# A change to a kernel

A Trainium2 kernel in raw Bass. Each change is traced through the code before it is run; then its result is given, and at the end why.

## The inputs

From the reference program:

~~~python
D_MODEL = 2048
BATCH = 1
SEQ = 256
DEPTH = 1
CHUNK = 64
Q_BLOCK = 128
SB_HEADS = 8
SB_HEAD_DIM = 128
D_SB = SB_HEADS * SB_HEAD_DIM
D_CONV = D_MODEL // 2
CONV_WIDTH = 31
D_FF = 4 * D_MODEL
EPS = 1e-6
IN_SPLITS = (D_SB, D_SB, D_SB, D_CONV, D_CONV, D_MODEL, D_MODEL)
D_IN = sum(IN_SPLITS)
MEM_LEN = 256
RMS_EPS = 1e-6
DN_HEAD_DIM = 128
DN_WIDTH = D_MODEL // 2
DN_HEADS = DN_WIDTH // DN_HEAD_DIM
DN_CONV = 4
DN_CHUNK = 64
RW_HEAD_DIM = 64
RW_WIDTH = D_MODEL - DN_WIDTH
RW_HEADS = RW_WIDTH // RW_HEAD_DIM
RW_DECAY_LORA = 64
RW_AAA_LORA = 64
RW_GATE_LORA = 128
RW_GN_EPS = 64e-5
DN_COLS = 4 * DN_WIDTH + 2 * DN_HEADS
RW_COLS = 3 * RW_WIDTH + RW_DECAY_LORA + RW_AAA_LORA + RW_GATE_LORA
IN_COLS = DN_COLS + RW_COLS
XA_HEADS = 4
XA_HEAD_DIM = 128
XA_WIDTH = XA_HEADS * XA_HEAD_DIM
FFN_HIDDEN = 4 * D_MODEL
_drawn_inputs = setup_inputs
def setup_inputs(seed=0):
    out = dict(first_inputs(seed))
    for name, value in second_inputs(seed + 1).items():
        if name != "x":
            out[name + "_2"] = value
    return out
def setup_inputs(seed=0):
    import zlib
    import numpy as np
    out = dict(_drawn_inputs(seed))
    spreads = {}
    factors = {'g_conv_ln': 3.865,
     'b_conv_ln': 4.654,
     'g_post_mix': 3.362,
     'g_pre_mlp': 3.772,
     'g_post_mlp': 4.06,
     'mix_norm_w_2': 4.854,
     'dn_norm_w_2': 64.0,
     'rw_w2_2': 64.0,
     'rw_a0_2': 5.393,
     'rw_a2_2': 5.964,
     'rw_k_k_2': 64.0,
     'rw_k_a_2': 8.0,
     'rw_ln_w_2': 175.908,
     'rw_ln_b_2': 200.0,
     'xa_norm_w_2': 42.911,
     'mem_norm_w_2': 43.053,
     'ffn_norm_w_2': 35.328,
     'final_norm_w_2': 21.082}
    for name, (base, spread) in spreads.items():
        noise = np.random.default_rng([zlib.crc32(name.encode()), seed]).standard_normal(out[name].shape)
        drawn = base * np.exp(spread * noise) if base else spread * noise
        out[name] = jnp.asarray(drawn.astype(out[name].dtype))
    for name, factor in factors.items():
        out[name] = (out[name] * factor).astype(out[name].dtype)
    return out
~~~

## The kernel

This version passes the check below. Parts that the changes do not touch are left out, as marked.

~~~python
from contextlib import ExitStack
import numpy as np
import concourse.bass as bass
from concourse import mybir
F32 = mybir.dt.float32
F32R = mybir.dt.float32r
ALU = mybir.AluOpType
ACT = mybir.ActivationFunctionType
AX = mybir.AxisListType
P = 128
T = 256
D = 2048
DT = D // P
EPS = 1e-6
PAD = 4
COLS = T + PAD
BW = 256
KG = 4
RING = 4
# ... lines 20 to 39 left out
LEVELS = 7
DN_H, RW_H, RW_D = 8, 16, 64
# ... lines 42 to 46 left out
    before = (i[:, None] < i[None, :]).astype(np.float32)
# ... lines 48 to 62 left out
        self.k0, self.x_from, self.bias, self.apart = k0, x_from, bias, apart
# ... lines 64 to 82 left out
    def done(self, ins, name, r=0):
        self.n += 1
        assert self.at(name, r) == self.n, (name, r, self.names[(self.n - 1) % len(self.names)])
        ins.then_inc(self.sem, 1)
    def wait(self, eng, name, r=0):
        eng.wait_ge(self.sem, self.at(name, r))
# ... lines 89 to 92 left out
def build_program(nc, a, out):
    plan = Plan()
    ctx = ExitStack()
    with ctx:
# ... lines 97 to 107 left out
        hi = at("hi", [P, RING, KG, BW], F32R)
        lo = at("lo", [P, RING, KG, BW], F32R)
        half = at("half", [P, 2, T], F32)
        sq = at("sq", [P, 2, T], F32)
# ... lines 112 to 118 left out
        work = at("work", [P, 64, COLS], F32)
# ... lines 120 to 131 left out
        p4 = ctx.enter_context(nc.psum_tensor("p4", [P, 4, 512], F32))
        ps = [p4[:, n] for n in range(4)]
# ... lines 134 to 160 left out
        dve_seq, act_seq = sem("dve_seq"), sem("act_seq")
# ... lines 162 to 168 left out
        masks_in, mem_in = sem("masks_in"), sem("mem_in")
        seq = {"dve": 0, "act": 0}
        def dve_link(ins):
            seq["dve"] += 1
            ins.then_inc(dve_seq, 1)
            nc.vector.wait_ge(dve_seq, seq["dve"])
        def act_link(ins):
            seq["act"] += 1
            ins.then_inc(act_seq, 1)
            nc.scalar.wait_ge(act_seq, seq["act"])
        def run_blocks(eng, n, unroll, body, after=None, each=None):
# ... lines 180 to 203 left out
        def split_hi(act, g, i, v, each=None):
# ... lines 205 to 211 left out
        def take_half(act, g, i, v):
# ... lines 213 to 218 left out
            else:
                for t in range(2):
                    c = g.bias + 2 * (i * g.unroll + v) + t
                    ins = nc.scalar.activation(half[:, t], pg[:, par, t, T:2 * T], ACT.Identity,
                                               bias=vec[:, bass.ds(c, 1)])
                ins.then_inc(half_out, 1)
        def gemm_act(act, g, after=None, follows=None, each=None):
            def block(i, v):
                split_hi(act, g, i, v + 1, each)
                take_half(act, g, i, v)
            run_blocks(act, g.blocks - 1, g.unroll, block, after, each)
            if follows:
                split_hi(act, follows, 0, 0, each)
            n = g.blocks - 1
            take_half(act, g, n // g.unroll, n % g.unroll)
            if after:
                after(n)
        def split_lo(dve, g, i, v, each=None):
# ... lines 237 to 243 left out
        def evacuate(dve, g, i, v):
# ... lines 245 to 266 left out
            nc.vector.tensor_copy(place, sq[:, :, :]).then_inc(rounded, 1)
            dve.wait_ge(rounded, own_sq)
            rest = into[:, bass.ds(tile + 2 * t, 2), T:2 * T]
            nc.vector.tensor_tensor(rest, sq[:, :, :], place.bitcast(F32), ALU.subtract).then_inc(evacuated, 1)
        def gemm_dve(dve, g, after=None, follows=None, each=None):
            def block(i, v):
                split_lo(dve, g, i, v + 1, each)
                evacuate(dve, g, i, v)
            run_blocks(dve, g.blocks - 1, g.unroll, block, after, each)
            if follows:
                split_lo(dve, follows, 0, 0, each)
            n = g.blocks - 1
            evacuate(dve, g, n // g.unroll, n % g.unroll)
            if after:
                after(n)
        def gemm_pe(pe, g, after=None, x_tiles=None, of=None, each=None):
            def block(i, v, waits=False):
                par = (g.b0 + v) % 2
                pe.wait_ge(evacuated, g.b0 + i * g.unroll + v + 1)
                for j in range(g.groups):
                    slot, turn, s = g.slab(i, v, j)
                    pe.wait_ge(lo_ready, s + 1 + RING)
                    if waits and of:
                        pe.wait_ge(evacuated, of.b0 + KG // 2 * (j + 1) + 2)
                    elif waits:
                        pe.wait_ge(x_ready, x_tiles + KG * (j + 1))
                    for t in range(2):
                        c = t * g.apart
                        for k in range(KG):
                            kk = g.x_from + j * KG + k
                            nc.tensor.matmul(pg[:, par, t, :], lhsT=hi[:, slot, k, c:c + P], rhs=g.x[:, kk, :],
                                             start=(j == 0 and k == 0), stop=False)
                            ins = nc.tensor.matmul(pg[:, par, t, 0:T], lhsT=lo[:, slot, k, c:c + P],
                                                   rhs=g.x[:, kk, 0:T], start=False,
                                                   stop=(j == g.groups - 1 and k == KG - 1))
                    ins.then_inc(slab_used, 1)
                    if each:
                        each()
            if x_tiles is not None or of:
                for v in range(g.unroll):
                    block(0, v, waits=(v == 0))
                    if after:
                        after(v)
                rest = g.blocks - g.unroll
                run_blocks(pe, rest, g.unroll, lambda i, v: block(i + 1, v),
                           (lambda t: after(t + g.unroll)) if after else None)
            else:
                run_blocks(pe, g.blocks, g.unroll, block, after, each)
        def square_tile(act, n, k, src, off, tile0):
            if n or k >= 2:
                act.wait_ge(norm_used, DT * n + k - 1)
            nc.scalar.activation(sq[:, k % 2], src[:, tile0 + k, off:off + T], ACT.Square).then_inc(norm_sq, 1)
        def norm_act(act, n, src, off, tile0, ready, k0=0):
# ... lines 320 to 324 left out
            nc.scalar.activation(rs[:, :], rs[:, :], ACT.Exp, scale=-0.5).then_inc(norm_rs, 1)
# ... lines 326 to 350 left out
        def norm_split_dve(dve, m, x, src, off, tile0, gain, x_tiles):
            for k in range(DT + 1):
                if k < DT:
                    if k >= 2:
                        dve.wait_ge(x_ready, x_tiles + k - 1)
# ... lines 356 to 358 left out
                if k:
                    dve.wait_ge(norm_hi, DT * m + k)
                    nc.vector.tensor_tensor(x[:, k - 1, T:2 * T], half[:, (k - 1) % 2],
                                            x[:, k - 1, 0:T].bitcast(F32), ALU.subtract).then_inc(x_ready, 1)
        def norm_add_dve(dve, n, added, tile0, gain):
            norm_rs_dve(dve, n)
            for k in range(DT + 1):
                if k < DT:
# ... lines 367 to 369 left out
                    nc.vector.scalar_tensor_tensor(out=half[:, k % 2], in0=work[:, tile0 + k, PAD:COLS],
                                                   scalar=gain(k), in1=rs[:, :], op0=ALU.mult,
                                                   op1=ALU.mult).then_inc(dve_seq, 1)
                if k:
                    dve.wait_ge(dve_seq, seq["dve"] - (1 if k < DT else 0))
# ... lines 375 to 394 left out
        both = lambda name: const(name)[:, None, :].to_broadcast([P, 2, P])
        def att_pe(pe, m):
# ... lines 397 to 407 left out
            if m % 2 == 0:
# ... lines 409 to 416 left out
                nc.tensor.transpose(ps[2][:, P:T], v[:, P:T], const("ident")).then_inc(att_vp, 1)
# ... lines 418 to 423 left out
        def att_act(act, m):
            h = m // 2
            if m % 2 == 0 and h > 0:
                act.wait_ge(att_o, h)
                nc.scalar.activation(xb[:, h - 1, 0:T], ps[3][:, 0:T], ACT.Copy).then_inc(att_hi, 1)
            if h >= SB_H:
                return
            if m % 2 == 0:
# ... lines 432 to 439 left out
                nc.scalar.activation(la[:, :], la[:, :], ACT.Ln, bias=1.0).then_inc(att_ln, 1)
            else:
                act.wait_ge(att_t, h + 1)
                nc.scalar.activation(la[:, :], zs[:, :], ACT.Exp).then_inc(att_a, 1)
        def att_dve(dve, m):
            h = m // 2
            if m % 2 == 0 and h > 0:
                dve.wait_ge(att_hi, h)
                nc.vector.tensor_tensor(xb[:, h - 1, T:2 * T], ps[3][:, 0:T], xb[:, h - 1, 0:T].bitcast(F32),
                                        ALU.subtract).then_inc(att_lo, 1)
            if h >= SB_H:
                return
            if m % 2 == 0:
# ... lines 453 to 455 left out
                nc.vector.tensor_scalar(zs[:, :], ps[0][:, 0:3 * P], SB_D ** -0.5, None, ALU.mult).then_inc(att_zs, 1)
# ... lines 457 to 459 left out
                nc.vector.tensor_tensor(diag(la), diag(la), both("before"), ALU.mult).then_inc(att_sp, 1)
# ... lines 461 to 480 left out
        def ln_act(act, m):
            if m == 0:
                act.wait_ge(ln_mid, 1)
                nc.scalar.activation(ln_tmp, conv_y, ACT.Square).then_inc(ln_sq, 1)
            if m == 2:
                act.wait_ge(ln_var, 1)
                act_link(nc.scalar.activation(rs[:, :], ps[1][:, 0:T], ACT.Ln, scale=1.0 / CV, bias=EPS))
                nc.scalar.activation(rs[:, :], rs[:, :], ACT.Exp, scale=-0.5).then_inc(ln_std, 1)
            if m == 3:
                act.wait_ge(ln_y, 1)
                for c in range(8):
                    ins = nc.scalar.activation(work[:, 16 + c, PAD:COLS], work[:, TY + c, PAD:COLS], ACT.Sigmoid,
                                               scale=v1("g_conv_ln", c), bias=v1("b_conv_ln", c))
# ... lines 494 to 497 left out
        def ln_dve(dve, m):
# ... lines 499 to 514 left out
            if m == 6:
                dve.wait_ge(ln_hi, 1)
                nc.vector.tensor_tensor(xb[:, 8:16, T:2 * T], conv_y, xb[:, 8:16, 0:T].bitcast(F32),
                                        ALU.subtract).then_inc(x_ready, 16)
        EPS_C = EPS
        const_eps = lambda x: x
        gates = lambda t0: work[:, t0:t0 + DT, PAD:COLS]
        last = lambda g: g.slab((g.blocks - 1) // g.unroll, (g.blocks - 1) % g.unroll, g.groups - 1)[2] + 1 + RING
        def blocks_out(eng, g):
            eng.wait_ge(evacuated, g.b0 + g.blocks + 2)
# ... lines 525 to 528 left out
        DQ, DK, DV, DZ, RR, RK, RV, RL, RG, GA, GB = 0, 8, 16, 24, 32, 40, 48, 56, 57, 58, 59
        g_dn = Gemm(plan, "dn", w2in, D, 0, 4096, xa, "store", (work, DQ, PAD))
        g_gab = Gemm(plan, "gab", w2in, D, 4096, BW, xa, "store", (work, GA, PAD), apart=DN_H)
        g_rw = Gemm(plan, "rw", w2in, D, 4112, 3328, xa, "store", (work, RR, PAD))
        g_mk = Gemm(plan, "mem_k", a["xa_wk_2"], D, 0, 512, xa, "store", (work, 0, PAD))
# ... lines 534 to 546 left out
        dn_rn = over("dn_rn", [P, 2, 2 * T], "xb", 24576)
        slot = lambda name, n: over(name, [P, 8, P], "xb", 4096 * n)
        dn_at_, dn_n, dn_x, dn_xt, dn_nm, dn_tt, dn_e, dn_v = (
# ... lines 550 to 556 left out
        dn_rr = over("dn_rr", [P, 8, T], "xb", 8192)
        dn_s8 = at("dn_s8", [P, T], F32)
        gt, gc, eg, nbeg = small[:, 0:32], small[:, 32:48], small[:, 48:64], small[:, 64:80]
# ... lines 560 to 564 left out
        rw_nm = over("rw_nm", [P, 8, P], "work", 25344)
# ... lines 566 to 571 left out
        rw_x = over("rw_x", [P, 8, P], "work", 16384)
        rw_xt = over("rw_xt", [P, 8, P], "work", 20480)
        rw_a = over("rw_a", [P, 8, T], "xa", 0)
        rw_kk = over("rw_kk", [P, 8, T], "xa", 8192)
        rw_mat = {n: over("rw_" + n, [P, 8, P], "xa", 16384 + 4096 * i) for i, n in enumerate(("ba", "ka", "br", "kr"))}
# ... lines 577 to 580 left out
        rw_tt = over("rw_tt", [P, 8, P], "xb", 16384 + 8192)
        mem = over("mem", [P, DT, T], "work", 16 * COLS * 4)
        xs = over("xs", [P, 8, T], "work", 16 * COLS * 4)
        xp = over("xp", [P, 8, T], "work", 16 * COLS * 4 + 8192)
# ... lines 585 to 592 stand in the diff
        def inverse_pe(pe, S, r, nm, x, xt, tt):
            for l in range(LEVELS):
                for s_, (n, four) in FOUR.items():
                    S.dve.wait(pe, f"m{l}{s_}", r)
                    if l:
                        S.dve.wait(pe, f"u{l - 1}{s_}", r)
                    for m in range(4):
# ... lines 600 to 605 stand in the diff
                    S.act.wait(pe, f"t{l}{s_}", r)
                    for m in range(4 * n, 4 * n + 4):
                        if l + 1 < LEVELS:
# ... lines 609 to 621 stand in the diff
            for s_, (n, four) in FOUR.items():
                S.dve.done(nc.vector.tensor_tensor(nm[:, four], n_[:, four], mask(0), ALU.mult), f"m0{s_}", r)
            for l in range(LEVELS):
# ... lines 625 to 646 stand in the diff
                                               (("pe", pe), ("dve", dve), ("act", act)))
        dn_acc, dn_sig, dn_silu = sem("dn_acc"), sem("dn_sig"), sem("dn_silu")
        def dn_conv_dve(dve, m):
            if m >= 1:
                pair = slice(2 * (m - 1), 2 * m)
                dve.wait_ge(dn_sig, m)
                if m <= 12:
                    nc.vector.tensor_tensor(work[:, pair, PAD:COLS], work[:, pair, PAD:COLS], dnc[:, pair],
                                            ALU.mult).then_inc(dn_silu, 1)
                else:
                    nc.vector.tensor_tensor(work[:, pair, PAD:COLS], work[:, pair, PAD:COLS],
                                            dnc[:, 2 * (m - 13):2 * (m - 12)], ALU.mult).then_inc(dn_silu, 1)
            if m < 12:
                dve.wait_ge(evacuated, g_dn.b0 + m + 3)
                for j in range(4):
                    for c in (2 * m, 2 * m + 1):
                        x = work[:, c, PAD - 3 + j:PAD - 3 + j + T]
                        if j == 0:
                            ins = nc.vector.tensor_scalar(dnc[:, c], x, v2("dn_conv_w_2", c), None, ALU.mult)
                        else:
                            ins = nc.vector.scalar_tensor_tensor(out=dnc[:, c], in0=x, scalar=v2("dn_conv_w_2", 24 * j + c),
                                                                 in1=dnc[:, c], op0=ALU.mult, op1=ALU.add)
                        if j < 3:
                            seq["dve"] += 1
                            ins.then_inc(dve_seq, 1)
                    if j < 3:
                        dve.wait_ge(dve_seq, seq["dve"])
                ins.then_inc(dn_acc, 1)
        def dn_conv_act(act, m):
            if m < 12:
                act.wait_ge(dn_acc, m + 1)
                pair = slice(2 * m, 2 * m + 2)
                nc.scalar.activation(work[:, pair, PAD:COLS], dnc[:, pair], ACT.Sigmoid).then_inc(dn_sig, 1)
            else:
                act.wait_ge(evacuated, g_dn.b0 + m + 3)
                act.wait_ge(dn_silu, m - 11)
                pair = slice(2 * m, 2 * m + 2)
                nc.scalar.activation(dnc[:, 2 * (m - 12):2 * (m - 11)], work[:, pair, PAD:COLS],
# ... lines 685 to 711 stand in the diff
                L2.dve.done(nc.vector.tensor_tensor(k, k, dn_rn[:, h % 2, T:2 * T], ALU.mult), "done", h)
# ... lines 713 to 743 stand in the diff
                for n, x in enumerate((s8, gb)):
# ... lines 745 to 752 stand in the diff
                  ["e", "eq", "v", "k"] + inv_act + ["v0", "s1", "v1"])
        quad = lambda n: p4[:, n:n + 2, :].rearrange("p a (b c) -> p (a b) c", b=4)
# ... lines 755 to 757 left out
        def dn_pe(pe, r):
            H = 4 * r
# ... lines 760 to 765 stand in the diff
            for n, (hh, c) in enumerate(units):
# ... lines 767 to 782 stand in the diff
            DN.pe.done(ins, "v", r)
            DN.dve.wait(pe, "attn", r)
# ... lines 785 to 808 stand in the diff
                nc.tensor.matmul(o(0), lhsT=dn_v0[:, hh], rhs=dn_at_[:, 2 * hh], start=True, stop=True)
# ... lines 810 to 820 stand in the diff
                ins = nc.scalar.activation(dn_v[:, n], quad(2)[:, n], ACT.Copy, scale=beta)
            DN.act.done(ins, "v", r)
            DN.pe.wait(act, "k", r)
# ... lines 824 to 834 stand in the diff
            for n, (hh, c) in enumerate(units):
                col = gc[:, 8 * c + H + hh:8 * c + H + hh + 1]
                ins = nc.vector.tensor_scalar(dn_e[:, n], quad(0)[:, n], col, 0.0, ALU.subtract, ALU.min)
            DN.dve.done(ins, "min", r)
# ... lines 839 to 866 stand in the diff
            for j in range(8):
# ... lines 868 to 893 stand in the diff
                  ["shift", "lora", "scan", "kkr", "kk", "k", "bonus", "bn", "sc", "rho", "alpha", "beta", "kappa", "t1", "t3"],
                  ["tanh", "w", "a", "sq", "root", "ep", "em", "t0", "t2"])
# ... lines 896 to 900 left out
        def rwp_pe(pe):
# ... lines 902 to 912 left out
            RP.act.wait(pe, "sq")
            RP.pe.done(eight("ones_head", rw_d), "kk")
            RP.dve.wait(pe, "bonus")
            RP.act.wait(pe, "root")
# ... lines 917 to 959 left out
        def rwp_dve(dve):
            blocks_out(dve, g_rw)
            for i, (t0, n) in enumerate(lots):
                if i:
                    dve.wait_ge(dve_seq, seq["dve"])
# ... lines 965 to 970 left out
                if i < 3:
                    seq["dve"] += 1
                    ins.then_inc(dve_seq, 1)
# ... lines 974 to 984 left out
            RP.act.wait(dve, "root")
# ... lines 986 to 1025 left out
        RW = Trio("rw", ["ba", "ka", "br", "kr"] + inv_pe + ["r0", "sa0", "st", "r1", "sa1", "y"],
# ... lines 1027 to 1030 left out
        def rw_pe(pe, r):
            if r:
                RW.dve.wait(pe, "y", r - 1)
            for i, (name, left, right) in enumerate(MATS):
                if name == "br":
                    RW.act.wait(pe, "ba", r)
                if name == "kr":
                    RW.dve.wait(pe, "ka", r)
                base = 2 * (i % 2)
                for hh, c in units:
                    n, j, hb = unit(hh, c), 2 * r + hh // 2, 64 * (hh % 2)
                    L, R = left[hb:hb + 64, j, c * P:(c + 1) * P], right[hb:hb + 64, j, c * P:(c + 1) * P]
                    bank, o = base + n // 4, (n % 4) * P
                    nc.tensor.matmul(p4[0:64, bank, o:o + P], lhsT=L[:, 0:64], rhs=R, start=True, stop=True)
                    ins = nc.tensor.matmul(p4[64:P, bank, o + 64:o + P], lhsT=L[:, 64:P], rhs=R[:, 64:P], start=True,
# ... lines 1046 to 1052 stand in the diff
            vtok = lambda hh, c: rw_vt[:, 2 * r + hh // 2, c, 64 * (hh % 2):64 * (hh % 2) + 64]
            for hh in range(4):
                ins = nc.tensor.matmul(ps[2 * (hh % 2)][:, (hh // 2) * 64:(hh // 2 + 1) * 64], lhsT=ka[:, unit(hh, 0)], rhs=vtok(hh, 0), start=True,
                                       stop=True)
            RW.pe.done(ins, "r0", r)
            RW.act.wait(pe, "r0", r)
            for hh in range(4):
                ins = nc.tensor.matmul(ps[1][:, hh * 64:(hh + 1) * 64], lhsT=rw_xt[:, unit(hh, 0)], rhs=rw_rh[:, head(hh)], start=True,
                                       stop=True)
            RW.pe.done(ins, "sa0", r)
            RW.act.wait(pe, "sa0", r)
# ... lines 1064 to 1069 left out
            RW.act.wait(pe, "st", r)
# ... lines 1071 to 1076 left out
            RW.act.wait(pe, "r1", r)
# ... lines 1078 to 1081 left out
            RW.act.wait(pe, "sa1", r)
# ... lines 1083 to 1091 left out
            RW.pe.done(ins, "y", r)
        def quarter(eng_op, name, base, mask):
            m, q = rw_mat[name], quad(base)
            a1 = eng_op(m[0:64, :, :], q[0:64], mask, slice(0, 64), slice(0, P))
            return eng_op(m[64:P, :, 64:P], q[64:P, :, 64:P], mask, slice(64, P), slice(64, P))
        def rw_act(act, r):
            copy = lambda o, i, *_: nc.scalar.activation(o, i, ACT.Copy)
            RW.pe.wait(act, "ba", r)
# ... lines 1100 to 1106 stand in the diff
                RW.pe.wait(act, name, r)
                if name == "st":
                    for j in range(2):
                        ins = nc.scalar.activation(rw_st[:, j], ps[2][:, 64 * j:64 * j + 64], ACT.Copy,
                                                   scale=fac[:, 2 * r + j:2 * r + j + 1])
                elif scale < 0:
                    ins = nc.scalar.activation(to[:, :, :].rearrange("p (a b) c -> p a b c", a=2),
                                               p4[:, 0:4:2, 0:P].rearrange("p a (b c) -> p a b c", b=2), ACT.Copy, scale=scale)
# ... lines 1115 to 1117 left out
        def rw_dve(dve, r):
# ... lines 1119 to 1124 left out
            RW.pe.wait(dve, "ka", r)
            RW.dve.done(quarter(masked("before"), "ka", 2, None), "ka", r)
            RW.pe.wait(dve, "kr", r)
            RW.dve.done(quarter(masked("incl"), "kr", 2, None), "kr", r)
            RW.act.wait(dve, "br", r)
# ... lines 1130 to 1136 stand in the diff
        RN = Trio("rwn", ["mean", "var", "gate"], ["mid", "rr", "y1", "y2", "y3", "y4", "lo"], ["sq", "root", "hi"])
        def rwn_pe(pe):
            RW.dve.wait(pe, "y", 3)
            RN.pe.done(eight("ones_head", rw_r), "mean")
            RN.act.wait(pe, "sq")
            RN.pe.done(eight("ones_head", rw_d), "var")
            RN.act.wait(pe, "root")
# ... lines 1144 to 1152 left out
            RN.act.done(nc.scalar.activation(rw_a[:, :, :], all4, ACT.Sqrt, scale=1.0 / RW_D, bias=const_eps(64e-5)), "root")
            RN.dve.wait(act, "y4")
            RN.act.done(nc.scalar.activation(xb[:, 8:16, 0:T], rw_r, ACT.Copy), "hi")
        def rwn_dve(dve):
# ... lines 1157 to 1159 left out
            RN.act.wait(dve, "root")
            RN.dve.done(nc.vector.reciprocal(rw_a[:, :, :], rw_a[:, :, :]), "rr")
            RN.dve.wait(dve, "rr")
# ... lines 1163 to 1173 left out
            RN.act.wait(dve, "hi")
# ... lines 1175 to 1209 left out
        def xat_dve(dve):
# ... lines 1211 to 1216 left out
            XA_.dve.done(nc.vector.tensor_reduce(xm[:, 8:16], xs[:, :, :], AX.X, ALU.add), "sum")
            XA_.dve.wait(dve, "sum")
# ... lines 1219 to 1223 left out
            XA_.act.wait(dve, "hi")
# ... lines 1225 to 1228 left out
        def _(sp):
# ... lines 1230 to 1240 left out
        def _(pool):
            pool.wait_ge(x_ready, 48)
            pool.dma_start(masks[:, :, :], a["masks"]).then_inc(masks_in, 16)
            pool.dma_start(al, a["dn_ab"]).then_inc(masks_in, 16)
            blocks_out(pool, g_rw)
            DF.dve.wait(pool, "lo")
            pool.dma_start(rw_lw[0:64, :], a["rw_w2_2"]).then_inc(lora_in, 16)
            pool.dma_start(rw_lw[64:P, :], a["rw_a2_2"]).then_inc(lora_in, 16)
            RW.dve.wait(pool, "y", 3)
# ... lines 1250 to 1252 left out
        def _(act):
# ... lines 1254 to 1264 left out
            nc.scalar.activation(gates(TGS), gates(TGS), ACT.Sigmoid).then_inc(gates_done, 1)
            nc.scalar.activation(gates(TGC), gates(TGC), ACT.Sigmoid).then_inc(gates_done, 1)
# ... lines 1267 to 1269 left out
            nc.scalar.activation(xa[:, :, 0:T], gates(TGS), ACT.Copy).then_inc(merged_hi, 1)
            gemm_act(act, g_wo, squares_beside(act, g_wo, 1, work, PAD, 16), follows=ff1[0])
            norm_act(act, 1, work, PAD, 16, lambda e, k: blocks_out(e, g_wo), DT - 2)
            norm_act(act, 2, resid, 0, 0, lambda e, k: e.wait_ge(norm_res, k + 1))
            norm_split_act(act, 1, xa)
            for g, n in zip(ff1, ff1[1:] + [g_dn]):
                gemm_act(act, g, squares_beside(act, g, 3, work, PAD, 16) if g is ff1[-1] else None, follows=n)
# ... lines 1277 to 1292 stand in the diff
            rwn_act(act)
            norm_act(act, 5, mem, 0, 0, lambda e, k: e.wait_ge(mem_in, 16))
            norm_split_act(act, 3, xa)
            gemm_act(act, g_mk, follows=g_mv)
            gemm_act(act, g_mv, follows=g_out)
            gemm_act(act, g_out, squares_beside(act, g_out, 6, resid, 0, 0), follows=g_xq)
# ... lines 1299 to 1309 left out
        def _(dve):
# ... lines 1311 to 1333 left out
            nc.vector.tensor_tensor(gates(TGS), gates(TGS), gates(TGC), ALU.add).then_inc(merged, 1)
            dve.wait_ge(merged_hi, 1)
            nc.vector.tensor_tensor(xa[:, :, T:2 * T], gates(TGS), xa[:, :, 0:T].bitcast(F32),
                                    ALU.subtract).then_inc(x_ready, 16)
            gemm_dve(dve, g_wo, follows=ff1[0])
            norm_add_dve(dve, 1, 0, 16, lambda k: v1("g_post_mix", k))
            norm_rs_dve(dve, 2)
            norm_split_dve(dve, 1, xa, resid, 0, 0, lambda k: v1("g_pre_mlp", k), 48)
            for g, n in zip(ff1, ff1[1:] + [g_dn]):
                gemm_dve(dve, g, follows=n)
# ... lines 1344 to 1359 stand in the diff
            rwn_dve(dve)
            norm_rs_dve(dve, 5)
            norm_split_dve(dve, 3, xa, mem, 0, 0, lambda k: v2("mem_norm_w_2", k), 80)
            gemm_dve(dve, g_mk, follows=g_mv)
            gemm_dve(dve, g_mv, follows=g_out)
            gemm_dve(dve, g_out, follows=g_xq)
# ... lines 1366 to 1379 left out
        def _(pe):
# ... lines 1381 to 1391 left out
            gemm_pe(pe, g_cvo)
            pe.wait_ge(x_ready, 48)
            gemm_pe(pe, g_wo, sums_beside(pe, 1))
            norm_pe(pe, 1, LATE)
            norm_pe(pe, 2)
            gemm_pe(pe, ff1[0], x_tiles=48)
            for n, g in enumerate(ff1[1:]):
# ... lines 1399 to 1413 stand in the diff
            for r in range(4):
                rw_pe(pe, r)
            rwn_pe(pe)
            RN.dve.wait(pe, "y4")
            norm_pe(pe, 5)
            gemm_pe(pe, g_mk, x_tiles=80)
            gemm_pe(pe, g_mv)
            DF.dve.wait(pe, "lo")
            RN.dve.wait(pe, "lo")
# ... lines 1423 to 1427 left out
            XA_.dve.wait(pe, "lo")
# ... lines 1429 to 1460 left out
~~~

## The check

Each version is built for the chip and then run in the instruction-level simulator with its race detector on. The run must end, and the outputs must be finite and agree with the reference within bounds. A version can fail by a data race, a semaphore race, a deadlock, NaN or inf, wrong values, a read of memory that it has not written, or a refusal by the build. The simulator fills memory that was never written with NaN and refuses most reads of bytes that still belong to an earlier tile.

## Change 1, to the kernel above

~~~diff
--- before.py
+++ after.py
@@ -585,8 +585,9 @@
         xv = over("xv", [P, 4, 2, P], "work", 16 * COLS * 4 + 16384)
         xm = small[:, 120:136]
         inv_pe = [x + s_ for l in range(LEVELS) for x in ([f"t{l}", f"u{l}"] if l else ["t0"]) for s_ in "ab"]
-        inv_dve = ["m0a", "m0b"] + [x for l in range(LEVELS) for s_ in "ab"
-                                    for x in ([f"m{l + 1}{s_}"] if l + 1 < LEVELS else []) + [f"u{l}{s_}"]]
+        inv_dve = ["m0a", "m0b", "m1a", "u0a", "m1b", "u0b"]
+        for l in range(1, LEVELS):
+            inv_dve += ([f"m{l + 1}a", f"m{l + 1}b"] if l + 1 < LEVELS else []) + [f"u{l}a", f"u{l}b"]
         inv_act = [f"t{l}{s_}" for l in range(1, LEVELS) for s_ in "ab"]
         FOUR = {"a": (0, slice(0, 4)), "b": (1, slice(4, 8))}
         bank4 = lambda n: ps[n].rearrange("p (b c) -> p b c", b=4)
@@ -600,6 +601,7 @@
                         ins = nc.tensor.matmul(bank4(n)[:, m], lhsT=nm[:, 4 * n + m],
                                                rhs=x[:, 4 * n + m] if l else const("ident"), start=True, stop=True)
                     S.pe.done(ins, f"t{l}{s_}", r)
+                yield
                 if not l:
                     continue
                 for s_, (n, four) in FOUR.items():
@@ -609,13 +611,17 @@
                             nc.tensor.matmul(bank4(n)[:, m % 4], lhsT=xt[:, m], rhs=tt[:, m], start=True, stop=True)
                         ins = nc.tensor.matmul(bank4(2 + n)[:, m % 4], lhsT=tt[:, m], rhs=xt[:, m], start=True, stop=True)
                     S.pe.done(ins, f"u{l}{s_}", r)
+                yield
         def inverse_act(act, S, r, tt):
+            yield
             for l in range(1, LEVELS):
                 for s_, (n, four) in FOUR.items():
                     S.pe.wait(act, f"t{l}{s_}", r)
                     if l > 1:
                         S.pe.wait(act, f"u{l - 1}{s_}", r)
                     S.act.done(nc.scalar.activation(tt[:, four], bank4(n), ACT.Copy), f"t{l}{s_}", r)
+                yield
+                yield
         def inverse_dve(dve, S, r, n_, nm, x, xt):
             mask = lambda l: masks[:, l, None, :].to_broadcast([P, 4, P])
             eye = const("ident")[:, None, :].to_broadcast([P, 4, P])
@@ -625,22 +631,24 @@
                 for s_, (n, four) in FOUR.items():
                     if not l:
                         S.dve.wait(dve, f"m0{s_}", r)
-                        nc.vector.tensor_tensor(xt[:, four], eye, nm[:, four], ALU.subtract).then_inc(dve_seq, 1)
-                        seq["dve"] += 1
-                        dve.wait_ge(dve_seq, seq["dve"])
+                        dve_link(nc.vector.tensor_tensor(xt[:, four], eye, nm[:, four], ALU.subtract))
                     S.pe.wait(dve, f"t{l}{s_}", r)
                     if l + 1 < LEVELS:
                         S.dve.done(nc.vector.tensor_tensor(nm[:, four], n_[:, four], mask(l + 1), ALU.mult),
                                    f"m{l + 1}{s_}", r)
                     if not l:
                         S.dve.done(nc.vector.tensor_tensor(x[:, four], eye, bank4(n), ALU.subtract), f"u0{s_}", r)
-                        continue
+                yield
+                if not l:
+                    continue
+                for s_, (n, four) in FOUR.items():
                     S.dve.wait(dve, f"u{l - 1}{s_}", r)
                     S.pe.wait(dve, f"u{l}{s_}", r)
                     if l + 1 < LEVELS:
                         nc.vector.tensor_tensor(x[:, four], x[:, four], bank4(n), ALU.subtract)
                     S.dve.done(nc.vector.tensor_tensor(xt[:, four], xt[:, four], bank4(2 + n), ALU.subtract),
                                f"u{l}{s_}", r)
+                yield
         class Trio:
             def __init__(self, name, pe, dve, act):
                 self.pe, self.dve, self.act = (Steps(sem(f"{name}_{e}"), x) for e, x in
@@ -685,27 +693,31 @@
                                      ACT.Sigmoid).then_inc(dn_sig, 1)
         L2 = Trio("l2", ["sum"], ["done"], ["sq", "root"])
         GT = Trio("gates2", ["t", "gc"], ["dt", "soft", "g", "t", "gc", "nbeg"], ["beta", "ln", "ea", "eg"])
-        def l2_pe(pe):
-            for h in range(DN_H):
+        def l2_pe(pe, m):
+            h = m - 9
+            if 0 <= h < DN_H:
                 L2.act.wait(pe, "sq", h)
                 if h >= 2:
                     L2.act.wait(pe, "root", h - 2)
                 L2.pe.done(nc.tensor.matmul(ps[h % 2], lhsT=const("ones"), rhs=sq[:, :, :].rearrange("p a b -> p (a b)"),
                                             start=True, stop=True), "sum", h)
-        def l2_act(act):
-            act.wait_ge(dn_silu, 16)
-            for h in range(DN_H):
-                if h:
-                    L2.pe.wait(act, "sum", h - 1)
-                L2.act.done(nc.scalar.activation(sq[:, :, :], work[:, DQ + h:DQ + h + 9:8, PAD:COLS], ACT.Square), "sq", h)
+        def l2_act(act, m):
+            h = m - 9
+            if 0 <= h < DN_H:
                 L2.pe.wait(act, "sum", h)
                 if h >= 2:
                     L2.dve.wait(act, "done", h - 2)
-                L2.act.done(nc.scalar.activation(dn_rn[:, h % 2], ps[h % 2], ACT.Sqrt, bias=EPS_C), "root", h)
-        def l2_dve(dve):
-            for h in range(DN_H):
+                act_link(nc.scalar.activation(dn_rn[:, h % 2], ps[h % 2], ACT.Ln, bias=EPS))
+                L2.act.done(nc.scalar.activation(dn_rn[:, h % 2], dn_rn[:, h % 2], ACT.Exp, scale=-0.5), "root", h)
+            h = m - 8
+            if 0 <= h < DN_H:
+                act.wait_ge(dn_silu, 8)
+                L2.act.done(nc.scalar.activation(sq[:, :, :], work[:, DQ + h:DQ + h + 9:8, PAD:COLS], ACT.Square), "sq", h)
+        def l2_dve(dve, m):
+            h = m - 9
+            if 0 <= h < DN_H:
                 L2.act.wait(dve, "root", h)
-                dve_link(nc.vector.reciprocal(dn_rn[:, h % 2], dn_rn[:, h % 2]))
+                dve.wait_ge(dn_silu, 8)
                 q, k = (work[:, t + h, PAD:COLS] for t in (DQ, DK))
                 nc.vector.scalar_tensor_tensor(out=q, in0=q, scalar=128 ** -0.5, in1=dn_rn[:, h % 2, 0:T],
                                                op0=ALU.mult, op1=ALU.mult)
@@ -713,31 +725,40 @@
         ga, gb, s8 = work[0:DN_H, GA, PAD:COLS], work[0:DN_H, GB, PAD:COLS], dn_s8[0:DN_H, :]
         def gates_act(act):
             blocks_out(act, g_gab)
+            act.wait_ge(masks_in, 32)
             GT.act.done(nc.scalar.activation(gb, gb, ACT.Sigmoid), "beta")
             GT.dve.wait(act, "dt")
             act_link(nc.scalar.activation(s8, ga, ACT.Abs))
             act_link(nc.scalar.activation(s8, s8, ACT.Exp, scale=-1.0))
             GT.act.done(nc.scalar.activation(s8, s8, ACT.Ln, bias=1.0), "ln")
             GT.act.done(nc.scalar.activation(ea[0:DN_H, :], al[:, 0:1], ACT.Exp), "ea")
+            yield
+            yield
             GT.pe.wait(act, "gc")
             GT.act.done(nc.scalar.activation(eg, ps[3][:, 0:16], ACT.Exp), "eg")
+            yield
         def gates_dve(dve):
             blocks_out(dve, g_gab)
+            dve.wait_ge(masks_in, 32)
             GT.dve.done(nc.vector.tensor_scalar(ga, ga, al[:, 1:2], None, ALU.add), "dt")
             GT.act.wait(dve, "ln")
             GT.dve.done(nc.vector.scalar_tensor_tensor(out=s8, in0=ga, scalar=0.0, in1=s8, op0=ALU.max, op1=ALU.add), "soft")
             GT.dve.wait(dve, "soft")
             GT.act.wait(dve, "ea")
             GT.dve.done(nc.vector.tensor_scalar(s8, s8, ea[0:DN_H, :], -1.0, ALU.mult, ALU.mult), "g")
+            yield
             GT.pe.wait(dve, "t")
             GT.dve.done(nc.vector.tensor_copy(gt, ps[2][:, 0:32]), "t")
+            yield
             GT.pe.wait(dve, "gc")
             GT.act.wait(dve, "eg")
             GT.dve.done(nc.vector.tensor_copy(gc, ps[3][:, 0:16]), "gc")
             GT.dve.wait(dve, "gc")
             GT.dve.done(nc.vector.scalar_tensor_tensor(out=nbeg, in0=gt[:, 16:32], scalar=-1.0, in1=eg, op0=ALU.mult,
                                                        op1=ALU.mult), "nbeg")
+            yield
         def gates_pe(pe):
+            yield
             GT.dve.wait(pe, "g")
             GT.act.wait(pe, "beta")
             for c in range(2):
@@ -745,8 +766,10 @@
                     ins = nc.tensor.transpose(ps[2][:, 16 * n + 8 * c:16 * n + 8 * c + 8], x[:, c * P:(c + 1) * P],
                                               const("ident")[0:DN_H, 0:DN_H])
             GT.pe.done(ins, "t")
+            yield
             GT.dve.wait(pe, "t")
             GT.pe.done(nc.tensor.matmul(ps[3][:, 0:16], lhsT=const("incl"), rhs=gt[:, 0:16], start=True, stop=True), "gc")
+            yield
         DN = Trio("dn",
                   ["row", "kk", "kq", "v", "k"] + inv_pe + ["v0", "s1", "m1", "v1", "o"],
                   ["min", "mask", "n", "n2", "attn", "qg"] + inv_dve + ["rhs1", "o"],
@@ -760,6 +783,8 @@
             q2 = lambda base, n: p4[:, base + n // 4, (n % 4) * P:(n % 4 + 1) * P]
             if r:
                 DN.dve.wait(pe, "o", r - 1)
+            else:
+                GT.dve.wait(pe, "nbeg")
             for n, (hh, c) in enumerate(units):
                 col = gt[:, 8 * c + H + hh:8 * c + H + hh + 1]
                 nc.tensor.matmul(q2(0, n), lhsT=col.to_broadcast([P, P]), rhs=const("incl"), start=True, stop=True)
@@ -767,16 +792,19 @@
                 col = gt[:, 16 + 8 * c + H + hh:16 + 8 * c + H + hh + 1]
                 ins = nc.tensor.matmul(q2(2, n), lhsT=col.to_broadcast([P, P]), rhs=const("ident"), start=True, stop=True)
             DN.pe.done(ins, "row", r)
+            yield
             DN.dve.wait(pe, "min", r)
             DN.act.wait(pe, "eq", r)
             for n, (hh, c) in enumerate(units):
                 k = chunk(DK + H + hh, c)
                 ins = nc.tensor.matmul(q2(0, n), lhsT=k, rhs=k, start=True, stop=True)
             DN.pe.done(ins, "kk", r)
+            yield
             DN.dve.wait(pe, "n", r)
             for n, (hh, c) in enumerate(units):
                 ins = nc.tensor.matmul(q2(0, n), lhsT=chunk(DK + H + hh, c), rhs=chunk(DQ + H + hh, c), start=True, stop=True)
             DN.pe.done(ins, "kq", r)
+            yield
             DN.dve.wait(pe, "n2", r)
             for n, (hh, c) in enumerate(units):
                 ins = nc.tensor.transpose(q2(2, n), chunk(DV + H + hh, c), const("ident"))
@@ -785,24 +813,29 @@
             for hh in range(4):
                 ins = nc.tensor.transpose(q2(0, hh), chunk(DK + H + hh, 0), const("ident"))
             DN.pe.done(ins, "k", r)
+            yield
             DN.act.wait(pe, "k", r)
-            inverse_pe(pe, DN, r, dn_nm, dn_x, dn_xt, dn_tt)
+            yield from inverse_pe(pe, DN, r, dn_nm, dn_x, dn_xt, dn_tt)
             DN.dve.wait(pe, f"u{LEVELS - 1}b", r)
             for hh in range(4):
                 ins = nc.tensor.matmul(q2(0, hh), lhsT=dn_xt[:, 2 * hh], rhs=dn_v[:, 2 * hh], start=True, stop=True)
             DN.pe.done(ins, "v0", r)
+            yield
             DN.act.wait(pe, "v0", r)
             for hh in range(4):
                 ins = nc.tensor.matmul(q2(1, hh), lhsT=dn_k0[:, hh], rhs=dn_v0[:, hh], start=True, stop=True)
             DN.pe.done(ins, "s1", r)
+            yield
             DN.act.wait(pe, "s1", r)
             for hh in range(4):
                 ins = nc.tensor.matmul(q2(2, hh), lhsT=chunk(DK + H + hh, 1), rhs=dn_s1[:, hh], start=True, stop=True)
             DN.pe.done(ins, "m1", r)
+            yield
             DN.dve.wait(pe, "rhs1", r)
             for hh in range(4):
                 ins = nc.tensor.matmul(q2(3, hh), lhsT=dn_xt[:, 2 * hh + 1], rhs=dn_v[:, 2 * hh + 1], start=True, stop=True)
             DN.pe.done(ins, "v1", r)
+            yield
             DN.act.wait(pe, "v1", r)
             for hh in range(4):
                 o = lambda c: p4[:, hh // 2, (hh % 2) * T + c * P:(hh % 2) * T + (c + 1) * P]
@@ -810,11 +843,15 @@
                 nc.tensor.matmul(o(1), lhsT=dn_s1[:, hh], rhs=chunk(DQ + H + hh, 1), start=True, stop=False)
                 ins = nc.tensor.matmul(o(1), lhsT=dn_v1[:, hh], rhs=dn_at_[:, 2 * hh + 1], start=False, stop=True)
             DN.pe.done(ins, "o", r)
+            yield
         def dn_act(act, r):
             H = 4 * r
             DN.dve.wait(act, "min", r)
             DN.act.done(nc.scalar.activation(dn_e[:, :, :], dn_e[:, :, :], ACT.Exp), "e", r)
             DN.act.done(nc.scalar.activation(dn_eq[:, :, :], quad(0)[:, 1:8:2, :], ACT.Exp), "eq", r)
+            yield
+            yield
+            yield
             DN.pe.wait(act, "v", r)
             for n, (hh, c) in enumerate(units):
                 beta = gt[:, 16 + 8 * c + H + hh:16 + 8 * c + H + hh + 1]
@@ -824,11 +861,16 @@
             for hh in range(4):
                 ins = nc.scalar.activation(dn_k0[:, hh], quad(0)[:, hh], ACT.Copy, scale=dn_e[:, 2 * hh, P - 1:P])
             DN.act.done(ins, "k", r)
-            inverse_act(act, DN, r, dn_tt)
+            yield
+            yield from inverse_act(act, DN, r, dn_tt)
             four = lambda n: ps[n].rearrange("p (b c) -> p b c", b=4)
             for name, bank, to in (("v0", 0, dn_v0), ("s1", 1, dn_s1), ("v1", 3, dn_v1)):
                 DN.pe.wait(act, name, r)
                 DN.act.done(nc.scalar.activation(to[:, :, :], four(bank), ACT.Copy), name, r)
+                yield
+                if name == "s1":
+                    yield
+            yield
         def dn_dve(dve, r):
             H = 4 * r
             DN.pe.wait(dve, "row", r)
@@ -839,28 +881,36 @@
             DN.act.wait(dve, "e", r)
             DN.dve.done(nc.vector.tensor_tensor(dn_e[:, :, :], dn_e[:, :, :],
                                                 const("incl")[:, None, :].to_broadcast([P, 8, P]), ALU.mult), "mask", r)
+            yield
             DN.dve.wait(dve, "mask", r)
             DN.pe.wait(dve, "kk", r)
             DN.dve.done(nc.vector.tensor_tensor(dn_n[:, :, :], quad(0), dn_e[:, :, :], ALU.mult), "n", r)
             DN.dve.wait(dve, "n", r)
             DN.dve.done(nc.vector.tensor_tensor(dn_n[:, :, :], dn_n[:, :, :], quad(2), ALU.mult), "n2", r)
+            yield
             DN.pe.wait(dve, "kq", r)
             DN.dve.done(nc.vector.tensor_tensor(dn_at_[:, :, :], quad(0), dn_e[:, :, :], ALU.mult), "attn", r)
             DN.act.wait(dve, "eq", r)
             q1 = work[:, DQ + H:DQ + H + 4, PAD + P:COLS]
             DN.dve.done(nc.vector.tensor_tensor(q1, q1, dn_eq[:, :, :], ALU.mult), "qg", r)
             DN.dve.wait(dve, "qg", r)
-            inverse_dve(dve, DN, r, dn_n, dn_nm, dn_x, dn_xt)
+            yield
+            yield from inverse_dve(dve, DN, r, dn_n, dn_nm, dn_x, dn_xt)
+            yield
+            yield
             DN.pe.wait(dve, "m1", r)
             for hh in range(4):
                 ins = nc.vector.scalar_tensor_tensor(out=dn_v[:, 2 * hh + 1], in0=quad(2)[:, hh],
                                                      scalar=nbeg[:, 8 + H + hh:8 + H + hh + 1], in1=dn_v[:, 2 * hh + 1],
                                                      op0=ALU.mult, op1=ALU.add)
             DN.dve.done(ins, "rhs1", r)
+            yield
+            yield
             DN.pe.wait(dve, "o", r)
             DN.dve.done(nc.vector.tensor_copy(work[:, DQ + H:DQ + H + 4, PAD:COLS],
                                               p4[:, 0:2, :].rearrange("p a (b c) -> p (a b) c", b=2)), "o", r)
-        DF = Trio("dnf", ["sum"], ["rr", "o1", "o2", "lo"], ["sq", "root", "hi"])
+            yield
+        DF = Trio("dnf", ["sum"], ["o1", "o2", "lo"], ["sq", "ln", "root", "hi"])
         all4 = p4[:, :, :].rearrange("p a (b c) -> p (a b) c", b=2)
         dn_o = work[:, DQ:DQ + 8, PAD:COLS]
         def eight(ones, src):
@@ -868,26 +918,42 @@
                 ins = nc.tensor.matmul(all4[:, j], lhsT=const(ones), rhs=src[:, j], start=True, stop=True)
             return ins
         def dnf_pe(pe):
+            yield
             DF.act.wait(pe, "sq")
             DF.pe.done(eight("ones", dn_sq), "sum")
+            yield
         def dnf_act(act):
             DN.dve.wait(act, "o", 1)
             DF.act.done(nc.scalar.activation(dn_sq[:, :, :], dn_o, ACT.Square), "sq")
+            yield
             DF.pe.wait(act, "sum")
-            DF.act.done(nc.scalar.activation(dn_rr[:, :, :], all4, ACT.Sqrt, scale=1.0 / 128, bias=EPS_C), "root")
+            DF.act.done(nc.scalar.activation(dn_rr[:, :, :], all4, ACT.Ln, scale=1.0 / 128, bias=EPS), "ln")
+            DF.act.wait(act, "ln")
+            DF.act.done(nc.scalar.activation(dn_rr[:, :, :], dn_rr[:, :, :], ACT.Exp, scale=-0.5), "root")
+            yield
             DF.dve.wait(act, "o2")
             DF.act.done(nc.scalar.activation(xb[:, 0:8, 0:T], dn_o, ACT.Copy), "hi")
         def dnf_dve(dve):
+            yield
             DF.act.wait(dve, "root")
-            DF.dve.done(nc.vector.reciprocal(dn_rr[:, :, :], dn_rr[:, :, :]), "rr")
-            DF.dve.wait(dve, "rr")
             DN.dve.wait(dve, "o", 1)
             DF.dve.done(nc.vector.scalar_tensor_tensor(out=dn_o, in0=dn_o, scalar=v2("dn_norm_w_2"), in1=dn_rr[:, :, :],
                                                        op0=ALU.mult, op1=ALU.mult), "o1")
+            yield
             DF.dve.wait(dve, "o1")
             DF.dve.done(nc.vector.tensor_tensor(dn_o, dn_o, work[:, DZ:DZ + 8, PAD:COLS], ALU.mult), "o2")
             DF.act.wait(dve, "hi")
             DF.dve.done(nc.vector.tensor_tensor(xb[:, 0:8, T:2 * T], dn_o, xb[:, 0:8, 0:T].bitcast(F32), ALU.subtract), "lo")
+        def dn_core(eng, gates, rounds, final):
+            yield from gates(eng)
+            for r in range(2):
+                yield from rounds(eng, r)
+            yield from final(eng)
+        def step_of(gen):
+            return lambda: next(gen, None)
+        def rest_of(gen):
+            for _ in gen:
+                pass
         lots = [(RR, 8), (RK, 8), (RV, 8), (RL, 2)]
         rw_r, rw_k, rw_v = (work[:, t:t + 8, PAD:COLS] for t in (RR, RK, RV))
         RP = Trio("rwp", ["w", "a", "kk", "bonus", "t0", "t1", "t2", "t3"],
@@ -1046,7 +1112,7 @@
                                            stop=True)
                 RW.pe.done(ins, name, r)
             RW.act.wait(pe, "br", r)
-            inverse_pe(pe, RW, r, rw_nm, rw_x, rw_xt, rw_tt)
+            rest_of(inverse_pe(pe, RW, r, rw_nm, rw_x, rw_xt, rw_tt))
             RW.dve.wait(pe, f"u{LEVELS - 1}b", r)
             ka, br, kr = rw_mat["ka"], rw_mat["br"], rw_mat["kr"]
             place = lambda hh: (2 * r + hh // 2, 64 * (hh % 2))
@@ -1100,7 +1166,7 @@
             RW.act.done(quarter(copy, "ba", 0, None), "ba", r)
             RW.pe.wait(act, "br", r)
             RW.act.done(quarter(copy, "br", 0, None), "br", r)
-            inverse_act(act, RW, r, rw_tt)
+            rest_of(inverse_act(act, RW, r, rw_tt))
             four = lambda n: ps[n][:, 0:T].rearrange("p (b c) -> p b c", b=4)
             for name, bank, to, scale in (("r0", 0, rw_rh, -1.0), ("sa0", 1, rw_sa[0], 1.0), ("st", 2, rw_st, None),
                                           ("r1", 0, rw_rh, -1.0), ("sa1", 1, rw_sa[1], 1.0)):
@@ -1130,7 +1196,7 @@
             br = rw_mat["br"]
             dve_link(nc.vector.tensor_tensor(br[:, :, :], br[:, :, :], const("incl")[:, None, :].to_broadcast([P, 8, P]),
                                              ALU.mult))
-            inverse_dve(dve, RW, r, rw_mat["ba"], rw_nm, rw_x, rw_xt)
+            rest_of(inverse_dve(dve, RW, r, rw_mat["ba"], rw_nm, rw_x, rw_xt))
             RW.pe.wait(dve, "y", r)
             RW.dve.done(nc.vector.tensor_copy(work[:, RR + 2 * r:RR + 2 * r + 2, PAD:COLS],
                                               ps[3].rearrange("p (j t) -> p j t", j=2)), "y", r)
@@ -1277,16 +1343,14 @@
             norm_act(act, 3, work, PAD, 16, lambda e, k: blocks_out(e, ff1[-1]), DT - 2)
             norm_act(act, 4, resid, 0, 0, lambda e, k: e.wait_ge(norm_res, DT + k + 1))
             norm_split_act(act, 2, xa)
-            gemm_act(act, g_dn, lambda m: dn_conv_act(act, m), follows=g_gab)
-            act.wait_ge(masks_in, 32)
-            gemm_act(act, g_gab, follows=g_rw)
-            gemm_act(act, g_rw, follows=g_mk)
-            gates_act(act)
-            l2_act(act)
-            L2.dve.wait(act, "done", DN_H - 1)
-            for r in range(2):
-                dn_act(act, r)
-            dnf_act(act)
+            def conv_l2(m):
+                dn_conv_act(act, m)
+                l2_act(act, m)
+            gemm_act(act, g_dn, conv_l2, follows=g_gab)
+            gemm_act(act, g_gab, lambda m: l2_act(act, 16), follows=g_rw)
+            core = dn_core(act, gates_act, dn_act, dnf_act)
+            gemm_act(act, g_rw, follows=g_mk, each=step_of(core))
+            rest_of(core)
             rwp_act(act)
             for r in range(4):
                 rw_act(act, r)
@@ -1344,16 +1408,14 @@
             norm_add_dve(dve, 3, 1, 16, lambda k: v1("g_post_mlp", k))
             norm_rs_dve(dve, 4)
             norm_split_dve(dve, 2, xa, resid, 0, 0, lambda k: v2("mix_norm_w_2", k), 64)
-            gemm_dve(dve, g_dn, lambda m: dn_conv_dve(dve, m), follows=g_gab)
-            dn_conv_dve(dve, 16)
-            dve.wait_ge(masks_in, 32)
-            gemm_dve(dve, g_gab, follows=g_rw)
-            gemm_dve(dve, g_rw, follows=g_mk)
-            gates_dve(dve)
-            l2_dve(dve)
-            for r in range(2):
-                dn_dve(dve, r)
-            dnf_dve(dve)
+            def conv_l2(m):
+                dn_conv_dve(dve, m)
+                l2_dve(dve, m)
+            gemm_dve(dve, g_dn, conv_l2, follows=g_gab)
+            gemm_dve(dve, g_gab, lambda m: conv_l2(16), follows=g_rw)
+            core = dn_core(dve, gates_dve, dn_dve, dnf_dve)
+            gemm_dve(dve, g_rw, follows=g_mk, each=step_of(core))
+            rest_of(core)
             rwp_dve(dve)
             for r in range(4):
                 rw_dve(dve, r)
@@ -1399,15 +1461,12 @@
                 gemm_pe(pe, g, sums_beside(pe, 3) if g is ff1[-1] else None, of=None if n % 2 else ff1[n])
             norm_pe(pe, 3, LATE)
             norm_pe(pe, 4)
-            gemm_pe(pe, g_dn, x_tiles=64)
-            gemm_pe(pe, g_gab)
-            gemm_pe(pe, g_rw)
-            gates_pe(pe)
-            l2_pe(pe)
+            gemm_pe(pe, g_dn, lambda m: l2_pe(pe, m), x_tiles=64)
+            gemm_pe(pe, g_gab, lambda m: l2_pe(pe, 16))
             L2.dve.wait(pe, "done", DN_H - 1)
-            for r in range(2):
-                dn_pe(pe, r)
-            dnf_pe(pe)
+            core = dn_core(pe, gates_pe, dn_pe, dnf_pe)
+            gemm_pe(pe, g_rw, each=step_of(core))
+            rest_of(core)
             rwp_pe(pe)
             RP.dve.wait(pe, "t3")
             RP.act.wait(pe, "t2")
~~~

### Trace

1. The diff in order.
 - `inv_dve` is reordered: m and u names are grouped per level.
 - `inverse_pe`, `inverse_act` and `inverse_dve` become generators. For l≥1, DVE issues both m writes before both u writes. The l=0 link goes through `dve_link`.
 - `l2_*` take a block number m and run beside `g_dn`/`g_gab` (sq, `ps[0:2]`, `dn_rn`). Sqrt plus reciprocal becomes Ln, then Exp(-0.5).
 - `gates_*`, `dn_*` and `dnf_*` gain yields. `masks_in` waits move into the gates, PE waits for `nbeg`, and DF loses "rr" and gains "ln".
 - `dn_core`, `step_of` and `rest_of` are new; the RW callers drain with `rest_of`.
 - The three engine programs run `dn_core` through `each` of `g_rw`.

2. Does the order of `done` match the name lists? At l=0 the code gives m0a, m0b, then per half m1, u0: m1a, u0a, m1b, u0b, as listed. At l=3 it gives m4a, m4b, u3a, u3b, as listed. At l=6 only u6a, u6b. DF act gives sq, ln, root, hi; DF dve gives o1, o2, lo. The asserts hold.

3. Does the new DVE order break the inverse? m{l+1}b now precedes u{l}a, but it waits t{l}b, which PE issues before u{l}a, so there is no cycle. nm is rewritten only after the t that read it. `t{l+1}a` waits m and u of its half, and u follows the DVE reads of banks n and 2+n. `dve_link` counts exactly as the removed lines did. Closed.

4. L2 beside `g_dn` (16 blocks). At m=8 act waits `dn_silu` 8, which DVE gives at its m=8 after `dn_sig` 8, from act's m=7. Pairs 0..7 are tiles 0..15, all of q and k. PE at m=9 waits sq 0, from act's m=8, which needs only PE block 8. Act at m=9 waits sum 0, does root 0, then writes sq 1, so the single sq buffer is rewritten only after PE read it. Sum h waits root h-2 for bank h%2; root h waits done h-2 for `dn_rn`. The last head, h=7, is at m=16 in `g_gab`: PE waits sq 7 from act m=15, and DVE runs `conv_l2(16)`. `split_hi(g_rw)` precedes act's wait there, so nothing loops back.

5. Memory of L2. `dn_rn` begins at byte 24576 of xb; 24 conv tiles of 1024 bytes end there if `dnc` starts at 0 (its line is left out). `dn_rn` takes 4096 and ends at 28672 of 32768. It shares `dn_e`'s place (slot 6), but `dn_e` is first written by DVE after its wait on PE's "row", which PE issues behind its wait on L2 "done" 7, and act's Exp waits "min". The removed act wait on "done" 7 is covered by that. Does the store evacuation use sq? The printed use belongs to the branch with `place`/`rest`; the store lines are left out.

6. Ln and Exp: `act_link` orders the in-place pair, and DF waits "ln" before its Exp. exp(-0.5 ln(s+eps)) is 1/sqrt. The bias EPS form already stands in `ln_act`. The Trainium skill puts both on ScalarE, with a budget of 400 ULP for exp, small against such a check. Legal and finite for nonnegative sums.

7. Can the interleave deadlock? `g_rw` has 13 blocks × 4 slabs = 52 PE calls. Act and DVE make 48 calls for blocks 1..12 plus 4 for the follower, assuming one call per slab (the split lines are left out). Call c on act or DVE then comes after splitting slab c+4; call c on PE after slab c. So PE call c must not wait on act or DVE calls beyond c, since those need a later PE slab, while DVE may wait on a PE call up to about c+4.

8. Gates are calls 0, 1, 2. DVE g at 0, PE t at 1, DVE t at 1, PE gc at 2, act eg at 2, DVE nbeg at 2. No PE wait points later.

9. First round, PE from call 3: row 3, kk 4, kq 5, v/k 6, t0 7, t1 8, u1 9, ..., t6 18, u6 19, v0 20, s1 21, m1 22, v1 23, o 24. Act: e/eq 3, v/k 6, t1 8, t6 18, v0 20, s1 21, v1 23, end of the round at 24. DVE: mask 3, n2 4, qg 5, m0 and u0 6, m2 at 7, u1 8, u6 18, rhs1 at 21, o at 23. DVE thus waits one call ahead: call 6 waits t0 of PE call 7, which has slab 7 ready (DVE has split through 10). PE u1 at 9 waits act t1 at 8. Fine.

10. Second round: DVE starts at 24, PE and act at 25, so DVE waits up to two calls ahead. DVE call 24 waits act e at 25, which needs `split_hi` of slab 29, hence PE slab 25; its lo exists, since DVE has passed 28. At a block edge, call 4m+3 waiting on PE 4m+5 needs block m-1 evacuated, done before DVE call 4m. Act's `take_half(m)` precedes its call 4m+4 and needs the same. DNF: DVE 46 waits act root at 48, which waits PE sum at 48, block 12, needing block 10 evacuated after call 43. DVE 47 waits act hi at 49, needing PE slab 49, while lo reaches 51. No cycle.

11. PSUM: the core uses `p4`, the gemm `pg`. Row of round 0 writes all four banks, and the new `GT.dve.wait(pe, "nbeg")` follows the reads of `ps[2]` and `ps[3]`. L2's banks close by PE's "done" 7 wait. PE writes after reads as before within a round.

12. SBUF overlap with `g_rw`, now live: it reads xa, writes work tiles 32..57, uses half, hi and lo. The core uses, among others, tiles 0..31, 58, 59, the eight xb slots (exactly 32768 bytes), small, `dn_s8` and `masks`. RW overlays on xa come later. Where `dn_eq`, `dn_k0`, `dn_v0`, `dn_s1`, `dn_v1` and `dn_sq` live is on left-out lines; xa or half there would be a race. `dn_s8` having storage of its own hints otherwise, but settles nothing.

13. `masks_in` 32 is awaited on act and DVE before `al` and the masks are read; PE's transposes use `const`. `rest_of` drains whatever remains before `rwp_*`.

14. No fault appears in the printed lines. The riskiest access is the `dn_core` scratch beside a gemm that still reads xa; for the printed buffers it closes by `slot` placing them in xb. The deadlock question closes by the call counts. The forecast is a pass, with doubt left for the unprinted scratch places.

Verdict before the run: it passes the check (chance of passing: 71 in 100).

### Result

The version passed the check.

## Why change 1 passed

A near version failed with a data race:

~~~text
PsumBankConflict: PSUM bank conflict (core 0): PE WRITE(p4) and the earlier Activation READ(p4) both use PSUM bank 7, partitions 0-31, and nothing orders them: the earlier instruction is Activation instruction #964 and engine PE is only synchronized with Activation instructions through #962.
Prior Instruction I-4729 : ACT Activation wait:S[gates2_pe]>=2 out=[dt.float32@small_61_set+48:[[160, 128], [1, 16]]] in=[dt.float32@p4_set+1536:[[2048, 128], [1, 16]], 0, 1, 0] func=ActivationFunctionType.Exp  update:S[gates2_act]++1
[cut]
~~~

From that version to this one:

~~~diff
--- before.py
+++ after.py
@@ -784,4 +784,6 @@
             if r:
                 DN.dve.wait(pe, "o", r - 1)
+            else:
+                GT.dve.wait(pe, "nbeg")
             for n, (hh, c) in enumerate(units):
                 col = gt[:, 8 * c + H + hh:8 * c + H + hh + 1]
~~~

The easiest place to break was PE's first "row" write of round 0. `q2(2, n)` for n = 4..7 writes p4's fourth bank, from which ScalarE reads `ps[3][:, 0:16]` for "eg" and DVE copies `gc`.

The near version lacks `GT.dve.wait(pe, "nbeg")`. Its message names the ScalarE Exp that waits `S[gates2_pe]>=2` and reads `p4_set+1536`. At 512 words a bank this is p4's index 3, which the message calls bank 7. PE was synchronized only through Activation #962; the read is #964. The PE instruction is cut off; it is likely a "row" matmul.

The added wait closes both reads: DVE issues `GT.act.wait(dve, "eg")` before the "gc" copy, and "nbeg" follows `GT.dve.wait(dve, "gc")`.

In the earlier passing kernel `gates_pe` came first, and `L2.dve.wait(pe, "done", DN_H - 1)` stood between it and `dn_pe`. DVE issued L2 after its gates, so that wait covered the "eg" read. The change moves L2 ahead of the gates, so the same line no longer covers it.

The rule is the message's: unordered accesses of two engines to one PSUM bank and partitions. The Trainium skill's PSUM page says the same per bank and quadrant, and that the hardware does not arbitrate. The chip was not run.

The trace in hindsight. Step 11 decided it: it names the "nbeg" wait against the round-0 row write. It says that this wait "follows the reads of `ps[2]` and `ps[3]`", which is true; it does not single out the ScalarE "eg" read of `ps[3]`, the read in the near version's message, which is covered through DVE's wait on "eg". Step 14 ranked the SBUF scratch as riskiest instead. 

Steps 5, 7 and 12 rested on left-out lines: the place of `dnc`, the store evacuation, one `each` call per slab, and the homes of `dn_eq`, `dn_k0` and the rest. Step 6 guessed at the check's bounds. The pass settles these doubts for the simulator only.

To carry over. When a stage is moved to run earlier, list each cross-engine read that its waits happened to cover. For every PSUM bank the next stage overwrites, find a wait that follows all readers, ScalarE's as well as DVE's.
